# A change to a kernel

A Trainium2 kernel in Tile for eight cores. Each change is traced through the code before it is run; then its result is given, and at the end why.

## The inputs

From the reference program:

~~~python
D_MODEL = 1024
BATCH = 1
SEQ = 512
DEPTH = 1
MLA_HEADS = 8
MLA_Q_LORA = 256
MLA_KV_LORA = 256
MLA_NOPE = 64
MLA_ROPE = 32
MLA_V = 64
ROPE_THETA = 10000.0
DIL_PAIRS = ((128, 1), (512, 4), (2048, 16))
DIL_GROUPS = 3
DIL_HEADS_PER_GROUP = 4
DIL_HEAD_DIM = 128
DIL_HEADS = DIL_GROUPS * DIL_HEADS_PER_GROUP
MEM_LEN = 256
MEM_HEADS = 4
MEM_HEAD_DIM = 128
D_FF = 2816
N_BRANCHES = 3
Q_BLOCK = 128
EPS = 1e-5
ALPHA = (2 * DEPTH) ** 0.25
BETA = (8 * DEPTH) ** -0.25
MLA_OUT = MLA_HEADS * MLA_V
DIL_OUT = DIL_HEADS_PER_GROUP * DIL_HEAD_DIM
DIL_QKV = 3 * DIL_HEADS * DIL_HEAD_DIM
MEM_OUT = MEM_HEADS * MEM_HEAD_DIM
GATE_COLS = N_BRANCHES * D_MODEL
IN_SPLITS = (MLA_Q_LORA, MLA_KV_LORA, MLA_ROPE, DIL_QKV, MEM_OUT, GATE_COLS)
IN_COLS = MLA_Q_LORA + MLA_KV_LORA + MLA_ROPE + DIL_QKV + MEM_OUT + GATE_COLS
kernel_name = "hybrid_gated_mla_dilated_mem_encoder"
_first_inputs = setup_float32
_narrow_inputs = setup_float32
~~~

The reference program's inputs, by name, type and shape, before any split over the cores:

~~~text
x: bfloat16 [1, 512, 1024]
mem: bfloat16 [1, 256, 1024]
w_in: bfloat16 [1, 1024, 8736]
mla_q_norm: bfloat16 [1, 256]
mla_kv_norm: bfloat16 [1, 256]
w_uq: bfloat16 [1, 256, 768]
w_ukv: bfloat16 [1, 256, 1024]
w_mem_kv: bfloat16 [1, 1024, 1024]
w_br_mla: bfloat16 [1, 512, 1024]
w_br_dil: bfloat16 [1, 512, 1024]
w_br_mem: bfloat16 [1, 512, 1024]
w_o: bfloat16 [1, 1024, 1024]
ffn1_w_gate: bfloat16 [1, 1024, 2816]
ffn1_w_up: bfloat16 [1, 1024, 2816]
ffn1_w_down: bfloat16 [1, 2816, 1024]
ffn2_w_gate: bfloat16 [1, 1024, 2816]
ffn2_w_up: bfloat16 [1, 1024, 2816]
ffn2_w_down: bfloat16 [1, 2816, 1024]
ln1_g: bfloat16 [1, 1024]
ln1_b: bfloat16 [1, 1024]
ln2_g: bfloat16 [1, 1024]
ln2_b: bfloat16 [1, 1024]
ln3_g: bfloat16 [1, 1024]
ln3_b: bfloat16 [1, 1024]
~~~

## The kernel

This version passes the check below. Parts that the changes do not touch are left out, as marked.

~~~python
import contextlib
import numpy as np
import ml_dtypes
import concourse.bass as bass
from concourse import mybir
BF = mybir.dt.bfloat16
F32, FR = mybir.dt.float32, mybir.dt.float32r
I32 = mybir.dt.int32
AF = mybir.ActivationFunctionType
OP = mybir.AluOpType
AX = mybir.AxisListType
GROUPS = [list(range(8))]
ALPHA = 2.0 ** 0.25
EPS = 1e-5
CORE = ("core_a", "core_b", "hbm")
def input_shard_spec():
    return {
        "ffn1_w_gate": (None, None, CORE),
        "ffn1_w_up": (None, None, CORE),
        "ffn1_w_down": (None, CORE, None),
        "ffn2_w_gate": (None, None, CORE),
        "ffn2_w_up": (None, None, CORE),
        "ffn2_w_down": (None, CORE, None),
        "w_uq": (None, None, CORE),
        "w_ukv": (None, None, CORE),
    }
def _rope():
    pos = np.arange(512, dtype=np.float32)
    inv = (1.0 / (10000.0 ** (np.arange(0, 32, 2, dtype=np.float32) / 32))).astype(np.float32)
    ang = pos[:, None] * inv[None, :]
    cos, sin = np.cos(ang).T, np.sin(ang).T
    return np.concatenate([cos, cos, -sin, sin], 0).astype(np.float32)
# ... lines 33 to 35 left out
    scale = np.float32(96.0 ** -0.5)
# ... lines 37 to 55 left out
    sl = (2.0 ** (-8.0 * np.arange(1, 13, dtype=np.float32) / 12)).reshape(3, 4)
# ... lines 57 to 61 left out
def kernel(tc, ins, outs):
    nc = tc.nc
    V, S, G, PE, SP = nc.vector, nc.scalar, nc.gpsimd, nc.tensor, nc.sync
# ... lines 65 to 75 left out
    SYNC = mybir.DependencyInfo(mybir.DependencyClass.Sync, mybir.DependencyReason.DATA)
    with contextlib.ExitStack() as es:
        W = es.enter_context(tc.sbuf_pool(name="wts", bufs=1))
        A = es.enter_context(tc.sbuf_pool(name="acts", bufs=1))
        T = es.enter_context(tc.sbuf_pool(name="tmp", bufs=2))
        P = es.enter_context(tc.psum_pool(name="ps", bufs=1))
        es.enter_context(tc.manual_schedule())
        def mmp(shape=(128, 512), dt=F32, name="mm"):
            return P.tile(list(shape), dt, name=name, tag="mm", bufs=4)
        def accp(shape=(128, 512), dt=F32, name="acc"):
            return P.tile(list(shape), dt, name=name, tag="acc", bufs=2)
        def tpp(shape=(128, 1024), dt=BF, name="tp"):
            return P.tile(list(shape), dt, name=name, tag="tp", bufs=1)
        def stp(shape=(128, 512), dt=F32, name="st"):
            return P.tile(list(shape), dt, name=name, tag="st", bufs=1)
        def mm(o, lhsT, rhs, start, stop, **k):
            return PE.matmul(o, lhsT=lhsT, rhs=rhs, start=start, stop=stop, **k)
        def evac(eng, o, i, scale=None):
            if eng == "V":
                if scale is None:
                    return V.tensor_copy(o, i)
                return V.tensor_scalar(out=o, in0=i, scalar1=scale, scalar2=None, op0=OP.mult)
            if scale is None:
                return S.copy(o, i)
            return S.activation(o, i, AF.Copy, scale=scale)
        wsrc = W.tile([128, 512], BF, name="wsrc")
        V.memset(wsrc[:], 1.0)
        epst = W.tile([128, 1], F32, name="epst")
        V.memset(epst[:], EPS)
        def preload(func):
            d = T.tile([128, 1], F32, name="preload")
            S.activation(d[:], epst[:], func)
        def warm(n, cols=512):
            ps = mmp(name="warm")
            for i in range(n):
                mm(ps[:, :cols], wsrc[:, 0:128], wsrc[:, :cols], True, True)
        hold = []
        def load(o, i, **k):
            d = SP.dma_start(out=o, in_=i, **k)
            while hold:
                tc.add_manual_dep(d.ins, hold.pop().ins.name, SYNC)
            return d
        kp = "(k p) f -> p k f"
        x_nat = W.tile([128, 4, 1024], BF, name="x_nat", tag="xw")
        xv = ins["x"][0].rearrange("(t p) d -> p t d", p=128)
        wg1 = W.tile([128, 8, 352], BF, name="wg1", tag="wg")
        wu1 = W.tile([128, 8, 352], BF, name="wu1", tag="wu")
        cst = W.tile([128, 3, 128], BF, name="cst")
        ident, ones_d, ones_c = (cst[:, i, :] for i in range(3))
# ... lines 125 to 138 left out
        def load_down(i):
            wd = W.tile([128, 3, 1024], BF, name=f"wd{i}", tag="wd")
            src = ins[f"ffn{i}_w_down"][0]
            load(wd[:, 0:2, :], src[0:256, :].rearrange("(m p) d -> p m d", p=128))
            load(wd[0:96, 2, :], src[256:352, :])
            return wd
        wd1 = load_down(1)
        load(cst[:, 1:3, :], consts_d[:, 1:3, :])
        xo_nat = A.tile([64, 1024], BF, name="xo_nat")
        load(xo_nat[:], ins["x"][0].rearrange("(j r) d -> r j d", r=8)[bass.ds(pid, 1), :, :])
        eyea = W.tile([128, 128], F32, name="eyea")
        load(eyea[:], eyea_d[:])
        lnt = W.tile([128, 6, 8], BF, name="lnt")
        ln_nat = W.tile([48, 128], BF, name="ln_nat")
        win = ins["w_in"][0].rearrange("(k p) c -> p k c", k=8)
        wdil = W.tile([128, 8, 9, 128], BF, name="wdil", tag="dw")
        dilv = win[:, :, 544:5152].rearrange("p k (g h c) -> p k g h c", g=9, h=4)
        def load_dil(*gs):
            for g in gs:
                load(wdil[:, :, g, :], dilv[:, :, g, bass.ds(head, 1), :])
# ... lines 159 to 162 left out
        rs_in = [A.tile([128, 8, 8, 32], BF, name=f"rsin{h}") for h in range(2)]
        rs_out = [A.tile([128, 8, 8, 32], BF, name=f"rsout{h}") for h in range(2)]
        h1own = A.tile([128, 2, 8, 32], BF, name="h1own")
        h1all = A.tile([128, 2, 8, 8, 32], BF, name="h1all")
        CH = ((0, 32), (32, 64))
        h2own = [A.tile([128, 8, b - a], BF, name=f"h2own{a}") for a, b in CH]
# ... lines 169 to 171 left out
        c_own = A.tile([128, 5, 64], BF, name="c_own")
        c_all = A.tile([128, 8, 5, 64], BF, name="c_all")
        g_in = [A.tile([128, 8, 3, 32], BF, name=f"g_in{c}") for c in range(2)]
        g_all = [A.tile([128, 8, 3, 32], BF, name=f"g_all{c}") for c in range(2)]
        x_in = [A.tile([128, 8, 3, 32], BF, name=f"x_in{c}") for c in range(2)]
        x_all = [A.tile([128, 8, 3, 32], BF, name=f"x_all{c}") for c in range(2)]
        f_in = [A.tile([128, 256], BF, name=f"f_in{a}") for a, b in CH]
# ... lines 179 to 181 left out
        sems = list(cc.sems)
        def xchg(o, i, acquire=None, **kw):
            sem = sems.pop(0)
            inc = cc.remote_dma_broadcast_einops(o, i, remote_sem=sem, **kw)
            cc.wait_inc(sem, inc, acquire=[o if acquire is None else acquire])
        xT = W.tile([128, 8, 2, 8, 32], BF, name="xT", tag="xtw")
        def transpose_x(t, hs=(0, 1)):
            for h in hs:
                tp = P.tile([128, 4, 16, 8], BF, name="tpx", tag=("acc", "tp", "st", "acc")[2 * (t % 2) + h], bufs=(2, 1, 1, 2)[2 * (t % 2) + h])
                for d in range(4):
                    PE.transpose(tp[:, d], x_nat[:, t, 128 * (4 * h + d):128 * (4 * h + d) + 128], ident)
                evac("VS"[(h + t) % 2], xT[:, 4 * h:4 * h + 4, t // 2, :, 16 * (t % 2):16 * (t % 2) + 16].rearrange("p d r j -> p d j r"), tp[:])
        class Ffn:
            def __init__(f, n, rhs, wg, wu, wd, rin, rout):
                f.n, f.rhs, f.w, f.wd, f.rin, f.rout = n, rhs, (wg, wu), wd, rin, rout
                f.hT = T.tile([128, 3, 8 * n], BF, name="hT")
                f.vv = []
            def gates(f):
# ... lines 200 to 205 left out
                for m in range(3):
                    k = 128 if m < 2 else 96
                    th = T.tile([128, 8 * f.n], F32, name="th")
                    S.activation(th[:k], f.ps[m][:k, 0, :], AF.Tanh, scale=0.5)
                    vv = T.tile([128, 8 * f.n], F32, name="vv", bufs=3)
                    V.scalar_tensor_tensor(out=vv[:k], in0=th[:k], scalar=1.0, in1=f.ps[m][:k, 0, :], op0=OP.add, op1=OP.mult)
                    f.vv.append(vv)
            def up(f, m, act=True):
                k = 128 if m < 2 else 96
                ps = f.ps[m]
                for dt in range(8):
                    mm(ps[:k, 1, :], f.w[1][:, dt, 128 * m:128 * m + k], f.rhs(dt), dt == 0, dt == 7)
                if act:
                    f.act(m)
            def up_all(f):
                for d0 in (0, 4):
                    for m in range(3):
                        k = 128 if m < 2 else 96
                        for dt in range(d0, d0 + 4):
                            mm(f.ps[m][:k, 1, :], f.w[1][:, dt, 128 * m:128 * m + k], f.rhs(dt), dt == 0, dt == 7)
                for m in range(3):
                    f.act(m)
            def act(f, m):
                k = 128 if m < 2 else 96
                V.tensor_tensor(out=f.hT[:k, m, :], in0=f.vv[m][:k], in1=f.ps[m][:k, 1, :], op=OP.mult)
            def down(f, engs, mids={}):
                def part(ps, c, o, ms):
                    for m in ms:
                        k = 128 if m < 2 else 96
                        mm(ps[:, o, :, :], f.wd[:k, m, 128 * c:128 * c + 128], f.hT[:k, m, :], m == 0, m == 2)
# ... lines 236 to 251 left out
                return last
        def rs_start(res, nd=8, pool=None):
            acc = (pool or accp)((128, nd, 32))
            mm(acc[:], eyea[:], res, True, False)
            return acc
        def rs_sum(acc, rout, start=False):
            for r in range(8):
                mm(acc[:], ident, rout[:, r], start and r == 0, r == 7)
        def rs_tree(rout, res):
            t4 = T.tile([128, 4, 8, 32], F32, name="t4", tag="sb", bufs=1)
            y = T.tile([128, 8, 32], F32, name="yt", bufs=1)
            def half(eng, d):
                for o, a, b in ((t4[:, :, d], rout[:, 0:4, d], rout[:, 4:8, d]), (t4[:, 0:2, d], t4[:, 0:2, d], t4[:, 2:4, d]), (t4[:, 0, d], t4[:, 0, d], t4[:, 1, d])):
                    eng.tensor_tensor(out=o, in0=a, in1=b, op=OP.add)
            def last():
                V.scalar_tensor_tensor(out=y[:], in0=res, scalar=ALPHA, in1=t4[:, 0], op0=OP.mult, op1=OP.add)
            return y, half, last
        class Ln:
            def __init__(f, idx, pieces=1):
                f.idx, f.n, f.np = idx, 32, 0
                f.t1 = T.tile([128, 8, 32], F32, name="ln_t1")
                f.ysq = T.tile([128, 8, 32], BF, name="ysq")
                f.ybf = T.tile([128, 8, 32], BF, name="ybf")
                f.nd = 8 // pieces
            def add(f, y, psum=True, eng=V):
                sl = slice(f.nd * f.np, f.nd * f.np + f.nd)
                f.np += 1
                f.y = y
                if psum:
                    V.tensor_copy(f.t1[:, sl], y)
                    f.y, y = f.t1[:], f.t1[:, sl]
                S.activation(f.ysq[:, sl], y, AF.Square)
                eng.tensor_copy(f.ybf[:, sl], y)
            def stats(f):
                f.st = stp((128, 2, f.n))
                for k, src in enumerate((f.ybf, f.ysq)):
                    for dt in range(8):
                        mm(f.st[:, k, :], ones_d, src[:, dt, :], dt == 0, dt == 7)
            def finish(f, outv):
                f.part1()
                f.part2()
                f.scale()
                return f.shift(outv)
            def part1(f, pool=False):
                n = f.n
                var = T.tile([128, n], F32, name="var")
                musq = T.tile([128, n], F32, name="musq")
                f.rstd = T.tile([128, n], F32, name="rstd")
                parts = ((V, slice(0, 4)), (G, slice(4, 8))) if pool else ((V, slice(0, 8)),)
                S.activation(musq[:], f.st[:, 0, :], AF.Square)
                for i, (_, sl) in enumerate(parts):
                    V.tensor_tensor(out=f.t1[:, sl], in0=f.y[:, sl], in1=f.bc(f.st[:, 0, :])[:, sl], op=OP.subtract)
                    if i == 0:
                        V.scalar_tensor_tensor(out=var[:], in0=f.st[:, 1, :], scalar=EPS, in1=musq[:], op0=OP.add, op1=OP.subtract)
                S.activation(f.rstd[:], var[:], AF.Sqrt)
                for eng, sl in parts:
                    eng.tensor_tensor(out=f.t1[:, sl], in0=f.t1[:, sl], in1=f.gb(0)[:, sl], op=OP.mult)
            def part2(f):
                V.reciprocal(f.rstd[:], f.rstd[:])
            def bc(f, a):
                return a.unsqueeze(1).to_broadcast([128, 8, f.n])
            def gb(f, k):
                return lnt[:, 2 * f.idx + k, :].unsqueeze(2).to_broadcast([128, 8, f.n])
            def scale(f, sl=slice(0, 8), eng=V):
                eng.tensor_tensor(out=f.t1[:, sl], in0=f.t1[:, sl], in1=f.bc(f.rstd[:])[:, sl], op=OP.mult)
            def shift(f, outv, sl=slice(0, 8), eng=V):
                return eng.tensor_tensor(out=outv, in0=f.t1[:, sl], in1=f.gb(1)[:, sl], op=OP.add)
            def copy32(f, out32):
                G.tensor_tensor(out=out32, in0=f.t1[:], in1=f.gb(1), op=OP.add)
        class LnTok:
            def __init__(f):
                f.ysq = T.tile([128, 8, 32], BF, name="ysq")
                f.ybf = T.tile([128, 8, 32], BF, name="ybf")
                f.tp = tpp((128, 2, 128))
                f.st = stp((128, 2, 32))
                f.stt = T.tile([128, 2, 32], F32, name="stt")
            def add(f, y, d0, nd):
                sl = slice(d0, d0 + nd)
                V.tensor_copy(f.ybf[:, sl], y)
                S.activation(f.ysq[:, sl], f.ybf[:, sl], AF.Square)
            def stats(f):
                for k, src in enumerate((f.ybf, f.ysq)):
                    if k:
                        for dt in range(8):
                            q, e = dt // 2, dt % 2
                            PE.transpose(f.tp[32 * q:32 * q + 32, e, :], f.ybf[:, dt, :], ident)
                    for dt in range(8):
                        mm(f.st[:, k, :], ones_d, src[:, dt, :], dt == 0, dt == 7)
            def part1(f):
                nv = T.tile([128, 1], F32, name="nvar")
                f.rstd = T.tile([128, 1], F32, name="rstd1")
                f.t1 = T.tile([128, 256], F32, name="ln_t1")
                V.transpose(out=f.stt[:].rearrange("p k t -> p (k t)"), in_=f.st[:].rearrange("p k t -> p (k t)"))
                m = f.stt[:, 0, 0:1]
                V.scalar_tensor_tensor(out=nv[:], in0=m, scalar=m, in1=f.stt[:, 1, 0:1], op0=OP.mult, op1=OP.subtract)
                S.activation(f.rstd[:], nv[:], AF.Sqrt, bias=epst[:], scale=-1.0)
                V.scalar_tensor_tensor(out=f.t1[:], in0=f.tp[:].rearrange("p a b -> p (a b)"), scalar=m, in1=gbt[:, 0, :], op0=OP.subtract, op1=OP.mult)
                V.reciprocal(f.rstd[:], f.rstd[:])
            def store(f, c, q0, nq):
                ps = slice(32 * q0, 32 * (q0 + nq))
                V.scalar_tensor_tensor(out=f_in[c][ps], in0=f.t1[ps], scalar=f.rstd[ps, 0:1], in1=gbt[ps, 1, :], op0=OP.mult, op1=OP.add)
                f.send(c, q0, nq)
            def send(f, c, q0, nq):
                ps = slice(32 * q0, 32 * (q0 + nq))
                xchg(f_all[c][ps], f_in[c][ps], repeat="R t f -> S t R f")
                SP.dma_start(out=ov[c, q0:q0 + nq], in_=f_all[c][ps])
        ov = out[0].rearrange("(h j r) (q d) -> h q j r d", h=2, r=8, q=4)
        gbt = W.tile([128, 2, 256], BF, name="gbt")
        h1f = A.tile([128, 8, 64], F32, name="h1f")
        h2f = [A.tile([128, 8, b - a], F32, name=f"h2f{a}") for a, b in CH]
        xoT = A.tile([128, 8, 64], F32, name="xoT")
# ... lines 363 to 371 left out
        rsA = fA.down("VSVVS")
        tp = tpp((128, 8, 64))
        for dt in range(8):
            PE.transpose(tp[:, dt, :], xo_nat[:, 128 * dt:128 * dt + 128], ident[0:64, 0:64])
        V.tensor_copy(xoT[:], tp[:])
        fB = Ffn(32, lambda dt: xT[:, dt, 1], wg1, wu1, wd1, [rs_in[1][:]], [rs_out[1][:]])
        fB.gates()
        preload(AF.Sqrt)
        accA = accp((128, 8, 32))
        rs_sum(accA, rs_out[0][:], True)
        yA = T.tile([128, 8, 32], F32, name="yt", bufs=1)
        V.scalar_tensor_tensor(out=yA[:], in0=xoT[:, :, 0:32], scalar=ALPHA, in1=accA[:], op0=OP.mult, op1=OP.add)
        lnA = Ln(0)
        lnA.add(yA[:], psum=False)
        tp = tpp((128, 48))
        PE.transpose(tp[:], ln_nat[:], ident[0:48, 0:48])
        V.tensor_copy(lnt[:].rearrange("p a k -> p (a k)"), tp[:])
        fB.up(0)
        lnA.stats()
        lnA.part1()
        fB.up(1)
        lnA.part2()
        lnA.scale()
        fB.up(2)
        h1A = lnA.shift(h1own[:, 0])
# ... lines 397 to 399 left out
        accB = rs_start(xoT[:, :, 32:64])
        hold.append(rsA)
        wmq = W.tile([128, 8, 128], BF, name="wmq")
        load_dil(1, 2)
        load(wmq[:], win[:, :, 5152:5664].rearrange("p k (h c) -> p k h c", h=4)[:, :, bass.ds(head, 1), :])
        load_dil(4, 5)
        hold.append(h1A)
        mem_nat = A.tile([128, 2, 1024], BF, name="mem_nat")
        load(mem_nat[:], ins["mem"][0].rearrange("(m p) d -> p m d", p=128))
        hold.append(rsB)
        wc = W.tile([128, 8, 576], BF, name="wc", tag="cw")
        load(wc[:, 0:4, 0:544], win[:, 0:4, 0:544])
        load(wc[:, 4:8, 0:544], win[:, 4:8, 0:544])
        cng = W.tile([128, 4], BF, name="cng")
        load(cng[:, 0:2], ins["mla_q_norm"][0].rearrange("(k p) -> p k", p=128), allow_slow_non_contiguous=True)
        load(cng[:, 2:4], ins["mla_kv_norm"][0].rearrange("(k p) -> p k", p=128), allow_slow_non_contiguous=True)
        kcs = W.tile([128, 64], F32, name="kcs")
        load(kcs[64:128, :], kown_d[bass.ds(pid, 1), :, :])
        lm = W.tile([128, 64], F32, name="lm")
        load(lm[64:128, :], lmat_d[64:128, :])
        wgt = W.tile([128, 8, 384], BF, name="wgt")
        load(wgt[:], win[:, :, 5664:8736].rearrange("p k (r c) -> p k r c", r=8)[:, :, bass.ds(pid, 1), :])
        h1sel = A.tile([128, 2, 8, 2, 2, 32], BF, name="h1sel", tag="hs")
        qT = A.tile([128, 4, 2, 2, 64], BF, name="qT")
        kT = A.tile([128, 2, 2, 2, 2, 32], BF, name="kT")
        kv0T = A.tile([128, 2, 2, 256], BF, name="kv0T")
        v0 = A.tile([128, 4, 128], BF, name="v0")
        v12 = A.tile([128, 2, 2, 128], BF, name="v12")
        def select(hf):
            hv = h1all[:, hf].rearrange("p (u s b) d j -> p u s b d j", u=2, s=2)
            for u in range(2):
                V.tensor_copy(h1sel[:, :, :, hf, u, :], hv[:, u, bass.ds(half_v, 1), :, :, :].rearrange("p s b d j -> p (s b) d j"))
        def proj_kv0(hf, eng):
            pk = mmp((128, 2, 256))
            for k in range(2):
                for dt in range(8):
                    mm(pk[:, k, :], wdil[:, dt, 3 + 3 * k, :], h1all[:, hf, :, dt, :], dt == 0, dt == 7)
            evac(eng, kv0T[:, :, hf, :], pk[:])
        def proj_q(hf, pq, q):
            for dt in range(8):
                mm(pq[:, q, :], wdil[:, dt, q, :] if q < 3 else wmq[:, dt, :], h1sel[:, :, dt, hf].rearrange("p b u j -> p b (u j)"), dt == 0, dt == 7)
        def evac_q(hf, pq, eng):
            evac(eng, qT[:, :, hf], pq[:].rearrange("p q (b f) -> p q b f", b=2), scale=128.0 ** -0.5)
        def proj_k(hf, eng):
            pk = mmp((128, 2, 128))
            for g in range(2):
                for dt in range(8):
                    mm(pk[:, g, :], wdil[:, dt, 4 + g, :], h1sel[:, :, dt, hf].rearrange("p b u j -> p b (u j)"), dt == 0, dt == 7)
            evac(eng, kT[:, :, :, hf].rearrange("p q b u j -> p q b (u j)"), pk[:].rearrange("p q (b f) -> p q b f", b=2))
        def gate_mm(pg, hf, b, d0):
            for dt in range(d0, d0 + 4):
                mm(pg[:], wgt[:, dt, 128 * b:128 * b + 128], h1all[:, hf, :, dt, :], dt == 0, dt == 7)
        def gate_act(pg, hf, b):
            return lambda: S.activation(g_in[hf][:, :, b, :], pg[:], AF.Tanh, scale=0.5)
        def proj_gate(hf, b):
            pg = mmp((128, 8, 32))
            gate_mm(pg, hf, b, 0)
            gate_mm(pg, hf, b, 4)
            return gate_act(pg, hf, b)
        def send_g(hf):
            f = lambda t: t[:].rearrange("p s b j -> p s (b j)")
            xchg(f(g_all[hf]), f(g_in[hf]), rearrange="R p S f -> S p R f", acquire=g_all[hf][:])
        select(0)
        proj_kv0(0, "S")
        pq = mmp((128, 4, 128))
        proj_q(0, pq, 0)
        rs_sum(accB, rs_out[1][:])
# ... lines 467 to 480 left out
        memT = A.tile([128, 8, 256], BF, name="memT")
        for mt in range(2):
            for h in range(2):
                tp = P.tile([128, 4, 128], BF, name="tpm", tag="mm", bufs=4)
                for d in range(4):
                    PE.transpose(tp[:, d, :], mem_nat[:, mt, 128 * (4 * h + d):128 * (4 * h + d) + 128], ident)
                evac("SV"[mt], memT[:, 4 * h:4 * h + 4, 128 * mt:128 * mt + 128], tp[:])
        pc = stp((128, 5, 64))
        for t in range(5):
            k = 128 if t < 4 else 64
            o = pc[:, t, :] if t < 4 else pc[64:128, t, :]
            for dt in range(8):
                mm(o, wc[:, dt, 128 * t:128 * t + k], h1own[:, :, dt, :], dt == 0, dt == 7)
        c32 = A.tile([128, 4, 64], F32, name="c32")
        csq = A.tile([128, 4, 64], BF, name="csq")
        S.activation(csq[:], pc[:, 0:4, :], AF.Square)
        kt = A.tile([128, 64], F32, name="kt")
        V.tensor_tensor(out=kt[64:128, :], in0=pc[64:128, 4, :], in1=kcs[64:128, :], op=OP.mult)
        V.tensor_tensor(out=c32[:], in0=pc[:, 0:4, :], in1=cng[:].unsqueeze(2).to_broadcast([128, 4, 64]), op=OP.mult)
        pg0 = mmp((128, 8, 32))
        gate_mm(pg0, 0, 0, 0)
        pst = mmp((128, 3, 64))
        for q in range(2):
            for t in range(2):
                mm(pst[:, q, :], ones_c, csq[:, 2 * q + t, :], t == 0, t == 1)
        mm(pst[64:128, 2, :], lm[64:128, :], kt[64:128, :], True, True)
        gate_mm(pg0, 0, 0, 4)
        ga = [gate_act(pg0, 0, 0)]
        crs = A.tile([128, 128], F32, name="crs")
        S.activation(crs[:].rearrange("p (q j) -> p q j", q=2), pst[:, 0:2, :], AF.Sqrt, bias=epst[:])
        S.copy(c_own[64:128, 4, :], pst[64:128, 2, :])
        V.reciprocal(crs[:], crs[:])
        for q in range(2):
            cd = V.tensor_tensor(out=c_own[:, 2 * q:2 * q + 2, :], in0=c32[:, 2 * q:2 * q + 2, :],
                                 in1=crs[:, 64 * q:64 * q + 64].unsqueeze(1).to_broadcast([128, 2, 64]), op=OP.mult)
        xchg(c_all[:], c_own[:], repeat="R p t j -> S p R t j")
        hold.append(h1B)
        wuq = W.tile([128, 2, 128], BF, name="wuq")
        load(wuq[:, :, 0:96], ins["w_uq"][0].rearrange("(k p) c -> p k c", p=128))
        wukv = W.tile([128, 2, 128], BF, name="wukv")
        load(wukv[:], ins["w_ukv"][0].rearrange("(k p) c -> p k c", p=128))
        tqs = W.tile([128, 512], F32, name="tqs")
        load(tqs[:], tq_d[:])
        load_dil(7)
        hold.append(cd)
        load_dil(8)
        slp = W.tile([128, 4], F32, name="slp")
        load(slp[:], slopes_d[bass.ds(pid, 1), :, :])
        dists = W.tile([128, 2, 768], BF, name="dists")
        load(dists[:], dist_d[bass.ds(half, 1), :, :, :])
        wmem = W.tile([128, 8, 2, 128], BF, name="wmem")
        memv = ins["w_mem_kv"][0].rearrange("(k p) (t h c) -> p k t h c", k=8, t=2, h=4)
        for t in range(2):
            load(wmem[:, :, t, :], memv[:, :, t, bass.ds(head, 1), :])
        wbd = [W.tile([128, 4, 1024], BF, name="wbdil", tag="xtw"), W.tile([128, 4, 1024], BF, name="wbmem", tag="cw")]
        load(wbd[0][:], ins["w_br_dil"][0].rearrange("(h p) c -> p h c", p=128))
        load(wbd[1][:], ins["w_br_mem"][0].rearrange("(h p) c -> p h c", p=128))
        wbm = W.tile([128, 4, 1024], BF, name="wbm", tag="xw")
        load(wbm[:], ins["w_br_mla"][0].rearrange("(h p) c -> p h c", p=128))
        wo = W.tile([128, 8, 1024], BF, name="wo", tag="dw")
        wov = ins["w_o"][0].rearrange("(k p) c -> p k c", p=128)
        ga += [proj_gate(0, 1), proj_gate(0, 2)]
        preload(AF.Tanh)
        for g in ga:
            g()
        send_g(0)
        select(1)
        proj_kv0(1, "S")
        G.tensor_copy(wuq[:, :, 96:112], wuq[:, :, 80:96])
        G.tensor_copy(wuq[:, :, 112:128], wuq[:, :, 64:80])
        qx = A.tile([128, 512], FR, name="qx")
        kx = A.tile([128, 512], FR, name="kx")
        vx = A.tile([128, 4, 2, 64], BF, name="vx")
        ps = mmp()
        for k in range(2):
            mm(ps[:], wuq[:, k, :], c_all[:, :, k, :], k == 0, k == 1)
        rj = lambda t, c: t[:].rearrange("p (r c j) -> p r c j", r=8, c=2)[:, :, c]
        for c in range(2):
            V.tensor_tensor(out=qx[:, 256 * c:256 * c + 256].rearrange("p (r j) -> p r j", r=8), in0=rj(ps, c), in1=rj(tqs, c), op=OP.mult)
        ps = mmp()
        for k in range(2):
            mm(ps[0:64, :], wukv[:, k, 0:64], c_all[:, :, 2 + k, :], k == 0, k == 1)
        S.copy(kx[0:64, :], ps[0:64, :])
        V.tensor_copy(kx[64:128, :].rearrange("p (r j) -> p r j", r=8), c_all[64:128, :, 4, :])
        ps = mmp((128, 4, 64))
        for t in range(4):
            for e in range(2):
# ... lines 568 to 571 left out
        kmT = A.tile([128, 256], BF, name="kmT")
        vm = A.tile([128, 2, 128], BF, name="vm")
        bias = A.tile([128, 2, 768], F32, name="bias")
        class Mla:
            def __init__(f, c, t):
                f.c, f.t = c, t
            def s1(f):
                f.ps = mmp()
                mm(f.ps[:], qx[:, 256 * f.c + 128 * f.t:256 * f.c + 128 * f.t + 128], kx[:], True, True)
            def s2(f):
                nm = T.tile([128, 1], F32, name="nm")
                V.tensor_reduce(out=nm[:], in_=f.ps[:], axis=AX.X, op=OP.max, negate=True)
                f.pr = T.tile([128, 512], BF, name="pr", bufs=3)
                f.den = T.tile([128, 1], F32, name="den", bufs=3)
                S.activation(f.pr[:], f.ps[:], AF.Exp, bias=nm[:], accum_out=f.den[:])
            def s4(f):
                rd = T.tile([128, 1], F32, name="rd")
                V.reciprocal(rd[:], f.den[:])
                V.tensor_scalar(out=f.pr[:], in0=f.pr[:], scalar1=rd[:], scalar2=None, op0=OP.mult)
            def s5(f, eng="S"):
                tp = tpx((128, 4, 128))
                for k in range(4):
                    PE.transpose(tp[:, k, :], f.pr[:, 128 * k:128 * k + 128], ident)
                f.pT = T.tile([128, 4, 128], BF, name="pT")
                evac(eng, f.pT[:], tp[:])
            def s7(f):
                po = accp((128, 128))
                for k in range(4):
                    mm(po[:], vx[:, k].rearrange("p e c -> p (e c)"), f.pT[:, k, :], k == 0, k == 3)
                f.last = S.activation(x_in[f.c][:, 4 * f.t:4 * f.t + 4, 2, :], po[:].rearrange("p (r j) -> p r j", r=4), AF.Copy, scale=slp[:, 3:4])
        class Dil:
            def __init__(f, c):
                f.c = c
            def s1(f):
                c = f.c
                f.ps0, f.ps1 = mmp(), mmp()
                q = lambda g: qT[:, g, c].rearrange("p b f -> p (b f)")
                mm(f.ps0[:], q(0), kv0T[:, 0].rearrange("p h f -> p (h f)"), True, True)
                for g in range(2):
                    for b in range(2):
                        mm(f.ps1[64 * b:64 * b + 64, 128 * g:128 * g + 128], qT[:, 1 + g, c, b], kT[:, g, b].rearrange("p h u j -> p (h u j)"), True, True)
                mm(f.ps1[:, 256:512], q(3), kmT[:], True, True)
            def s2(f):
                c = f.c
                sb = T.tile([128, 768], F32, name="sb", bufs=1)
                mx = T.tile([128, 4], F32, name="mx")
                nx = T.tile([128, 2], F32, name="nx")
                V.tensor_tensor_reduce(out=sb[:, 0:512], in0=f.ps0[:], in1=bias[:, c, 0:512], scale=1.0, scalar=-3.0e38, op0=OP.add, op1=OP.max, accum_out=mx[:, 0:1])
                V.tensor_tensor_reduce(out=sb[:, 512:768], in0=f.ps1[:, 0:256], in1=bias[:, c, 512:768], scale=1.0, scalar=mx[:, 0:1], op0=OP.add, op1=OP.max, accum_out=mx[:, 1:2])
                V.tensor_reduce(out=nx[:, 1:2], in_=f.ps1[:, 256:512], axis=AX.X, op=OP.max, negate=True)
                V.tensor_scalar(out=nx[:, 0:1], in0=mx[:, 1:2], scalar1=-1.0, scalar2=None, op0=OP.mult)
                f.pr = T.tile([128, 1024], BF, name="prd")
                f.den = T.tile([128, 2], F32, name="dend")
                S.activation(f.pr[:, 0:768], sb[:], AF.Exp, bias=nx[:, 0:1], accum_out=f.den[:, 0:1])
                S.activation(f.pr[:, 768:1024], f.ps1[:, 256:512], AF.Exp, bias=nx[:, 1:2], accum_out=f.den[:, 1:2])
            def s4(f):
                rd = T.tile([128, 2], F32, name="rdd")
                V.reciprocal(rd[:], f.den[:])
                V.tensor_scalar(out=f.pr[:, 0:768], in0=f.pr[:, 0:768], scalar1=rd[:, 0:1], scalar2=None, op0=OP.mult)
                V.tensor_scalar(out=f.pr[:, 768:1024], in0=f.pr[:, 768:1024], scalar1=rd[:, 1:2], scalar2=None, op0=OP.mult)
            def s5(f):
                tp = tpx((128, 8, 128))
                for k in range(8):
                    PE.transpose(tp[:, k, :], f.pr[:, 128 * k:128 * k + 128], ident)
                f.pT = T.tile([128, 8, 128], BF, name="pTd")
                evac("V", f.pT[:], tp[:])
            def s7(f):
                po = accp((128, 2, 2, 2, 32))
                dil = po[:, 0].rearrange("p b u j -> p b (u j)")
                for k in range(4):
                    mm(po[:, 0], v0[:, k, :], f.pT[:, k, :], k == 0, False)
                for b in range(2):
                    for k in range(2):
                        mm(dil[:, b], v12[:, b, k, :], f.pT[:, 4 + k, 64 * b:64 * b + 64], False, b == 1 and k == 1)
                for k in range(2):
                    mm(po[:, 1], vm[:, k, :], f.pT[:, 6 + k, :], k == 0, k == 1)
                xv = x_in[f.c][:].rearrange("p (u s b) x j -> p u s b x j", u=2, s=2)
                for x in range(2):
                    f.last = evac("V", xv[:, :, bass.ds(half_v, 1), :, x, :].rearrange("p u s b j -> p (u s) b j"), po[:, x].rearrange("p b u j -> p u b j"), scale=0.5)
        def send_x(c):
            f = lambda t: t[:].rearrange("p s x j -> p s (x j)")
            xchg(f(x_all[c]), f(x_in[c]), rearrange="R p S f -> S p R f", acquire=x_all[c][:])
        def fill_gate(b):
            proj_gate(1, b)()
            if b == 2:
                send_g(1)
        def fill_q():
            pq = mmp((128, 4, 128))
            for q in range(4):
                proj_q(1, pq, q)
            evac_q(1, pq, "V")
        def fill_k():
            proj_k(1, "V")
            tp = mmp((128, 4, 128), BF)
            for k in range(4):
                PE.transpose(tp[:, k, :], kv0T[:, 1, k // 2, 128 * (k % 2):128 * (k % 2) + 128], ident)
            evac("V", v0[:], tp[:])
        def fill_v12():
            for b in range(2):
                pv = mmp((128, 2, 128))
                for dt in range(8):
                    mm(pv[:].rearrange("p g c -> p (g c)"), h1sel[:, b, dt].rearrange("p h u j -> p (h u j)"), wdil[:, dt, 7:9, :], dt == 0, dt == 7)
                evac("V", v12[:, b], pv[:])
        def fill_bias():
            for g, (lo, hi) in enumerate(((0, 512), (512, 640), (640, 768))):
                S.activation(bias[:, :, lo:hi], dists[:, :, lo:hi], AF.Copy, scale=slp[:, g:g + 1])
        def fill_mem_kv():
            ps = mmp()
            for dt in range(8):
                mm(ps[:, 0:256], wmem[:, dt, 0, :], memT[:, dt, :], dt == 0, dt == 7)
            for mt in range(2):
                for dt in range(8):
                    mm(ps[:, 256 + 128 * mt:384 + 128 * mt], memT[:, dt, 128 * mt:128 * mt + 128], wmem[:, dt, 1, :], dt == 0, dt == 7)
            evac("V", kmT[:], ps[:, 0:256])
            evac("S", vm[:], ps[:, 256:512].rearrange("p (m c) -> p m c", m=2))
        tpi = [0]
        def tpx(shape):
            tpi[0] += 1
            return P.tile(list(shape), BF, name="tpa", tag=("tp", "st")[tpi[0] % 2], bufs=1)
        fill_bias()
        for c in range(2):
            G.memset(x_in[c][:], 0.0)
        gy = [A.tile([128, 2, 8, 32], F32, name=f"gy{c}", tag=("hs", f"gy{c}")[c]) for c in range(2)]
        mrg = [A.tile([128, 8, 32], BF, name=f"mrg{c}") for c in range(2)]
        asel = [A.tile([128, 4, 2, 32], BF, name=f"asel{c}") for c in range(2)]
        msel = [A.tile([128, 4, 32], BF, name=f"msel{c}") for c in range(2)]
        def pick(c):
            G.tensor_copy(asel[c][:], x_all[c][:].rearrange("p (h s) x j -> p h s x j", s=2)[:, :, bass.ds(srcs_g, 1), 0:2, :].rearrange("p h s x j -> p h (s x) j"))
            mv = x_all[c][:, :, 2, :].rearrange("p (h e) j -> p h e j", e=2)
            G.tensor_tensor(out=msel[c][:], in0=mv[:, :, 0, :], in1=mv[:, :, 1, :], op=OP.add)
        def branch(w, src, pool):
            ps = pool((128, 8, 32))
            for c in range(8):
                for h in range(4):
                    mm(ps[:, c, :], w[:, h, 128 * c:128 * c + 128], src[:, h], h == 0, h == 3)
            return ps
        def branches(c, pools):
            return [branch(w, src, p) for w, src, p in zip((wbd[0], wbd[1], wbm), (asel[c][:, :, 0], asel[c][:, :, 1], msel[c]), pools)]
        def gating(c, ps):
            gv = g_all[c][:].rearrange("p r k j -> p (r k) j").rearrange("p (b d) j -> p b d j", b=3)
            y = gy[c]
            gated = lambda o, b, p: V.scalar_tensor_tensor(out=o, in0=gv[:, b], scalar=1.0, in1=p[:], op0=OP.add, op1=OP.mult)
            gated(y[:, 0], 1, ps[0])
            yield
            gated(y[:, 1], 2, ps[1])
            yield
            V.tensor_tensor(out=y[:, 0], in0=y[:, 0], in1=y[:, 1], op=OP.add)
            gated(y[:, 1], 0, ps[2])
            V.tensor_tensor(out=mrg[c][:], in0=y[:, 0], in1=y[:, 1], op=OP.add)
            yield
        def w_out(c, acc, d0, n):
            for dt in range(n):
                for ct in range(8):
                    mm(acc[:, dt, :], wo[:, ct, 128 * (d0 + dt):128 * (d0 + dt) + 128], mrg[c][:, ct], False, dt == n - 1 and ct == 7)
        MA0, MA1, DA, MB0, DB, MB1 = Mla(0, 0), Mla(0, 1), Dil(0), Mla(1, 0), Dil(1), Mla(1, 1)
        def start(it):
            it.s1()
            it.s2()
        fill_k()
        start(MA0)
        fill_v12()
        start(MA1)
        MA0.s4()
        MA1.s4()
        fill_mem_kv()
        MA0.s5()
        MA1.s5()
        start(DA)
        fill_q()
        DA.s4()
        MA0.s7()
        MA1.s7()
        fill_gate(0)
        DA.s5()
        start(MB0)
        DA.s7()
        send_x(0)
        pick(0)
        DB.s1()
        MB0.s4()
        DB.s2()
        start(MB1)
        MB0.s5("V")
        fill_gate(1)
        bA = branches(0, (mmp, accp, mmp))
        gA = gating(0, bA)
        next(gA)
        DB.s4()
        MB1.s4()
        MB0.s7()
        next(gA)
        DB.s5()
        next(gA)
        fill_gate(2)
        MB1.s5()
        DB.s7()
        acc2 = [rs_start(h1f[:, 4 * h:4 * h + 4, 0:32], 4, mmp) for h in range(2)]
        MB1.s7()
        load(wo[:, 0:2, :], wov[:, 0:2, :])
        hold.append(DA.last)
        load(wo[:, 2:4, :], wov[:, 2:4, :])
        load(wo[:, 4:8, :], wov[:, 4:8, :])
        wg2 = W.tile([128, 8, 352], BF, name="wg2", tag="wg")
        wu2 = W.tile([128, 8, 352], BF, name="wu2", tag="wu")
        load(wg2[:], ins["ffn2_w_gate"][0].rearrange(kp, k=8))
        send_x(1)
        pick(1)
        hold.append(MB1.last)
        load(wu2[:], ins["ffn2_w_up"][0].rearrange(kp, k=8))
        preload(AF.Sqrt)
        l2 = [Ln(1, 2), Ln(1)]
        for h in range(2):
            w_out(0, acc2[h], 4 * h, 4)
            l2[0].add(acc2[h][:])
        warm(1)
        l2[0].stats()
        acc21 = rs_start(h1f[:, :, 32:64])
        bB = branches(1, (mmp, mmp, accp))
        l2[0].part1(True)
        l2[0].part2()
        for h in range(2):
            sl = slice(4 * h, 4 * h + 4)
            l2[0].scale(sl)
            h2A = l2[0].shift(h2own[0][:, sl], sl)
            xchg(h2all[:, 0, :, sl], h2own[0][:, sl], repeat="R p d j -> S p R d j")
        hold.append(h2A)
        wd2 = load_down(2)
        for k, nm in enumerate(("ln3_g", "ln3_b")):
            for q in range(4):
                load(gbt[32 * q:32 * q + 32, k, :], ins[nm][0][256 * q:256 * q + 256].unsqueeze(0).to_broadcast([32, 256]))
        l2[0].copy32(h2f[0][:])
        preload(AF.Tanh)
        for _ in gating(1, bB):
            pass
        F = [Ffn(32, lambda dt, c=c: h2all[:, c, :, dt, :], wg2, wu2, wd2,
                 [rs_in[0][:]] if c == 0 else split(rs_in[1]), [rs_out[0][:]] if c == 0 else split(rs_out[1])) for c in range(2)]
        o30 = A.tile([128, 8, 32], BF, name="o30")
        F[0].gates()
# ... lines 810 to 817 left out
        l2[1].part2()
        l2[1].scale()
        F[0].up(2)
        l2[1].shift(h2own[1][:])
# ... lines 822 to 825 left out
        preload(AF.Sqrt)
        y, half, last = rs_tree(rs_out[0][:], h2f[0][:])
        half(G, slice(4, 8))
        half(V, slice(0, 4))
        F[1].up(0)
        F[1].up(1)
        last()
        n0 = Ln(2)
        n0.add(y[:], psum=False, eng=G)
        F[1].up(2)
        F[1].down("SVSSS", {-1: lambda: (n0.stats(), n0.part1()), 0: n0.part2, 1: lambda: (n0.scale(), n0.shift(o30[:]))})
        accs = [rs_start(h2f[1][:, 4 * h:4 * h + 4], 4) for h in range(2)]
        n1 = LnTok()
        tp = mmp((128, 2, 128), BF)
        for dt in range(8):
            PE.transpose(tp[32 * (dt // 2):32 * (dt // 2) + 32, dt % 2, :], o30[:, dt, :], ident)
        V.tensor_copy(f_in[0][:], tp[:].rearrange("p a b -> p (a b)"))
        n1.send(0, 0, 4)
        for h in range(2):
# ... lines 845 to 851 left out
~~~

## The check

Each version is built for the chip and then run in the instruction-level simulator with its race detector on. The run must end, and the outputs must be finite and agree with the reference within bounds. A version can fail by a data race, a semaphore race, a deadlock, NaN or inf, wrong values, a read of memory that it has not written, or a refusal by the build. The simulator fills memory that was never written with NaN and refuses most reads of bytes that still belong to an earlier tile. Tile gives a tile its slot at its first write; tiles of one tag take their slots in the order in which the code first writes them, while other ready work may be reordered; a deadlock over slots is found when the kernel is built.

## Change 1, to the kernel above

~~~diff
--- before.py
+++ after.py
@@ -536,7 +536,8 @@
         load(wbd[0][:], ins["w_br_dil"][0].rearrange("(h p) c -> p h c", p=128))
         load(wbd[1][:], ins["w_br_mem"][0].rearrange("(h p) c -> p h c", p=128))
         wbm = W.tile([128, 4, 1024], BF, name="wbm", tag="xw")
-        load(wbm[:], ins["w_br_mla"][0].rearrange("(h p) c -> p h c", p=128))
+        wbmv = ins["w_br_mla"][0].rearrange("(h p) c -> p h c", p=128)
+        load(wbm[:, 0:2, :], wbmv[:, 0:2, :])
         wo = W.tile([128, 8, 1024], BF, name="wo", tag="dw")
         wov = ins["w_o"][0].rearrange("(k p) c -> p k c", p=128)
         ga += [proj_gate(0, 1), proj_gate(0, 2)]
@@ -610,31 +611,40 @@
                 for g in range(2):
                     for b in range(2):
                         mm(f.ps1[64 * b:64 * b + 64, 128 * g:128 * g + 128], qT[:, 1 + g, c, b], kT[:, g, b].rearrange("p h u j -> p (h u j)"), True, True)
-                mm(f.ps1[:, 256:512], q(3), kmT[:], True, True)
+            def s1m(f):
+                mm(f.ps1[:, 256:512], qT[:, 3, f.c].rearrange("p b f -> p (b f)"), kmT[:], True, True)
             def s2(f):
                 c = f.c
                 sb = T.tile([128, 768], F32, name="sb", bufs=1)
                 mx = T.tile([128, 4], F32, name="mx")
-                nx = T.tile([128, 2], F32, name="nx")
+                nx = T.tile([128, 1], F32, name="nx")
                 V.tensor_tensor_reduce(out=sb[:, 0:512], in0=f.ps0[:], in1=bias[:, c, 0:512], scale=1.0, scalar=-3.0e38, op0=OP.add, op1=OP.max, accum_out=mx[:, 0:1])
                 V.tensor_tensor_reduce(out=sb[:, 512:768], in0=f.ps1[:, 0:256], in1=bias[:, c, 512:768], scale=1.0, scalar=mx[:, 0:1], op0=OP.add, op1=OP.max, accum_out=mx[:, 1:2])
-                V.tensor_reduce(out=nx[:, 1:2], in_=f.ps1[:, 256:512], axis=AX.X, op=OP.max, negate=True)
-                V.tensor_scalar(out=nx[:, 0:1], in0=mx[:, 1:2], scalar1=-1.0, scalar2=None, op0=OP.mult)
+                V.tensor_scalar(out=nx[:], in0=mx[:, 1:2], scalar1=-1.0, scalar2=None, op0=OP.mult)
                 f.pr = T.tile([128, 1024], BF, name="prd")
                 f.den = T.tile([128, 2], F32, name="dend")
-                S.activation(f.pr[:, 0:768], sb[:], AF.Exp, bias=nx[:, 0:1], accum_out=f.den[:, 0:1])
-                S.activation(f.pr[:, 768:1024], f.ps1[:, 256:512], AF.Exp, bias=nx[:, 1:2], accum_out=f.den[:, 1:2])
-            def s4(f):
-                rd = T.tile([128, 2], F32, name="rdd")
-                V.reciprocal(rd[:], f.den[:])
-                V.tensor_scalar(out=f.pr[:, 0:768], in0=f.pr[:, 0:768], scalar1=rd[:, 0:1], scalar2=None, op0=OP.mult)
-                V.tensor_scalar(out=f.pr[:, 768:1024], in0=f.pr[:, 768:1024], scalar1=rd[:, 1:2], scalar2=None, op0=OP.mult)
+                S.activation(f.pr[:, 0:768], sb[:], AF.Exp, bias=nx[:], accum_out=f.den[:, 0:1])
+            def s2m(f):
+                nxm = T.tile([128, 1], F32, name="nxm")
+                V.tensor_reduce(out=nxm[:], in_=f.ps1[:, 256:512], axis=AX.X, op=OP.max, negate=True)
+                S.activation(f.pr[:, 768:1024], f.ps1[:, 256:512], AF.Exp, bias=nxm[:], accum_out=f.den[:, 1:2])
+            def s4(f, i=0):
+                sl = (slice(0, 768), slice(768, 1024))[i]
+                rd = T.tile([128, 1], F32, name="rdd")
+                V.reciprocal(rd[:], f.den[:, i:i + 1])
+                V.tensor_scalar(out=f.pr[:, sl], in0=f.pr[:, sl], scalar1=rd[:], scalar2=None, op0=OP.mult)
             def s5(f):
-                tp = tpx((128, 8, 128))
-                for k in range(8):
+                tp = tpx((128, 6, 128))
+                for k in range(6):
                     PE.transpose(tp[:, k, :], f.pr[:, 128 * k:128 * k + 128], ident)
-                f.pT = T.tile([128, 8, 128], BF, name="pTd")
+                f.pT = T.tile([128, 6, 128], BF, name="pTd")
                 evac("V", f.pT[:], tp[:])
+            def s5m(f):
+                tp = tpx((128, 2, 128))
+                for k in range(2):
+                    PE.transpose(tp[:, k, :], f.pr[:, 768 + 128 * k:896 + 128 * k], ident)
+                f.pTm = T.tile([128, 2, 128], BF, name="pTm")
+                evac("S", f.pTm[:], tp[:])
             def s7(f):
                 po = accp((128, 2, 2, 2, 32))
                 dil = po[:, 0].rearrange("p b u j -> p b (u j)")
@@ -644,7 +654,7 @@
                     for k in range(2):
                         mm(dil[:, b], v12[:, b, k, :], f.pT[:, 4 + k, 64 * b:64 * b + 64], False, b == 1 and k == 1)
                 for k in range(2):
-                    mm(po[:, 1], vm[:, k, :], f.pT[:, 6 + k, :], k == 0, k == 1)
+                    mm(po[:, 1], vm[:, k, :], f.pTm[:, k, :], k == 0, k == 1)
                 xv = x_in[f.c][:].rearrange("p (u s b) x j -> p u s b x j", u=2, s=2)
                 for x in range(2):
                     f.last = evac("V", xv[:, :, bass.ds(half_v, 1), :, x, :].rearrange("p u s b j -> p (u s) b j"), po[:, x].rearrange("p b u j -> p u b j"), scale=0.5)
@@ -668,13 +678,16 @@
             evac("V", v0[:], tp[:])
         def fill_v12():
             for b in range(2):
-                pv = mmp((128, 2, 128))
+                pv = accp((128, 2, 128))
                 for dt in range(8):
                     mm(pv[:].rearrange("p g c -> p (g c)"), h1sel[:, b, dt].rearrange("p h u j -> p (h u j)"), wdil[:, dt, 7:9, :], dt == 0, dt == 7)
                 evac("V", v12[:, b], pv[:])
-        def fill_bias():
+        def fill_bias(c, eng):
             for g, (lo, hi) in enumerate(((0, 512), (512, 640), (640, 768))):
-                S.activation(bias[:, :, lo:hi], dists[:, :, lo:hi], AF.Copy, scale=slp[:, g:g + 1])
+                if eng is S:
+                    S.activation(bias[:, c, lo:hi], dists[:, c, lo:hi], AF.Copy, scale=slp[:, g:g + 1])
+                else:
+                    eng.tensor_scalar(out=bias[:, c, lo:hi], in0=dists[:, c, lo:hi], scalar1=slp[:, g:g + 1], scalar2=None, op0=OP.mult)
         def fill_mem_kv():
             ps = mmp()
             for dt in range(8):
@@ -688,9 +701,10 @@
         def tpx(shape):
             tpi[0] += 1
             return P.tile(list(shape), BF, name="tpa", tag=("tp", "st")[tpi[0] % 2], bufs=1)
-        fill_bias()
+        fill_bias(0, S)
         for c in range(2):
             G.memset(x_in[c][:], 0.0)
+        fill_bias(1, G)
         gy = [A.tile([128, 2, 8, 32], F32, name=f"gy{c}", tag=("hs", f"gy{c}")[c]) for c in range(2)]
         mrg = [A.tile([128, 8, 32], BF, name=f"mrg{c}") for c in range(2)]
         asel = [A.tile([128, 4, 2, 32], BF, name=f"asel{c}") for c in range(2)]
@@ -729,48 +743,58 @@
             it.s2()
         fill_k()
         start(MA0)
+        start(MA1)
+        DA.s1()
         fill_v12()
-        start(MA1)
+        DA.s2()
         MA0.s4()
         MA1.s4()
         fill_mem_kv()
         MA0.s5()
         MA1.s5()
-        start(DA)
+        DA.s1m()
+        DA.s4()
+        DA.s5()
+        DA.s2m()
         fill_q()
-        DA.s4()
         MA0.s7()
         MA1.s7()
+        DA.s4(1)
+        MB0.s1()
+        DA.s5m()
         fill_gate(0)
-        DA.s5()
-        start(MB0)
         DA.s7()
         send_x(0)
         pick(0)
+        MB0.s2()
         DB.s1()
+        DB.s1m()
+        DB.s2()
+        fill_gate(1)
         MB0.s4()
-        DB.s2()
         start(MB1)
         MB0.s5("V")
-        fill_gate(1)
+        fill_gate(2)
+        DB.s2m()
+        DB.s4()
+        DB.s4(1)
+        DB.s5()
+        DB.s5m()
+        MB0.s7()
+        MB1.s4()
         bA = branches(0, (mmp, accp, mmp))
         gA = gating(0, bA)
         next(gA)
-        DB.s4()
-        MB1.s4()
-        MB0.s7()
         next(gA)
-        DB.s5()
-        next(gA)
-        fill_gate(2)
         MB1.s5()
         DB.s7()
         acc2 = [rs_start(h1f[:, 4 * h:4 * h + 4, 0:32], 4, mmp) for h in range(2)]
         MB1.s7()
-        load(wo[:, 0:2, :], wov[:, 0:2, :])
+        next(gA)
         hold.append(DA.last)
-        load(wo[:, 2:4, :], wov[:, 2:4, :])
-        load(wo[:, 4:8, :], wov[:, 4:8, :])
+        load(wbm[:, 2:4, :], wbmv[:, 2:4, :])
+        for h in range(2):
+            load(wo[:, :, 512 * h:512 * h + 512], wov[:, :, 512 * h:512 * h + 512])
         wg2 = W.tile([128, 8, 352], BF, name="wg2", tag="wg")
         wu2 = W.tile([128, 8, 352], BF, name="wu2", tag="wu")
         load(wg2[:], ins["ffn2_w_gate"][0].rearrange(kp, k=8))
~~~

### Trace

1. The hunks, in order.
   - wbm: the single load of `wbm` (W, tag "xw", [128,4,1024]) becomes `load(wbm[:, 0:2, :], ...)`, with a view `wbmv` kept for later.
   - Dil: `s1` loses the memory matmul, which becomes `s1m` on `ps1[:, 256:512]`. `s2` loses the memory max and Exp, which become `s2m` with a new tile `nxm`. `s4` takes an index. `s5` covers 6 blocks and a new `s5m` covers 2, into `pTm`. `s7` reads `f.pTm`.
   - fill_v12: `pv` moves from tag "mm" to tag "acc".
   - fill_bias: one c per call, on S or G.
   - The schedule is reordered. The rest of wbm is loaded late under a hold on `DA.last`. wo is loaded in two column halves.

2. Does splitting Dil leave any byte unwritten? `s2` writes `pr[:, 0:768]` and `den[:, 0:1]`; `s2m` writes `pr[:, 768:1024]` and `den[:, 1:2]`. `s4(0)` reads den column 0 and scales the first 768; `s4(1)` reads den column 1 and scales the rest. `s5` reads pr blocks 0 to 5, and `s5m` reads 768+128k to 896+128k for k = 0, 1, so up to 1024. For DA the order is s2, s1m, s4, s5, s2m, s4(1), s5m, s7. For DB it is s1, s1m, s2, s2m, s4, s4(1), s5, s5m, s7. Every read follows its write. In `s7`, `f.pT[:, 4 + k, ...]` ends at block 5, and pT has 6. This closes.

3. Is kmT written before `DA.s1m`? `fill_mem_kv()` comes before it and does `evac("V", kmT[:], ...)`. The late start matmul into ps1 clears has_written bits over its bank and quadrants but, per the Trainium skill's PSUM page, not data. The `ps1[:, 0:256]` groups are complete by then and are only read. This closes.

4. Can the "mm" ring (4 slots) close a cycle? First writes from fill_k on: proj_k pk 1, its tp 2, MA0 3, MA1 4, DA.ps0 5, DA.ps1 6, mem_kv 7, fill_q 8, MB0 9, gate(0) 10, DB.ps0 11, DB.ps1 12, gate(1) 13, MB1 14, gate(2) 15, branch dil 16, branch mla 17, acc2 18 and 19.
   - Tile n finds a free slot if tile n-4 and all before it are finished. For 5 and 6, 1 and 2 are both evacuated in fill_k. For 9, 5 is last read in DA.s2. For 10, 6 is last read in DA.s2m, which precedes fill_gate(0).
   - For 13, 9 is read in MB0.s2, already issued. For 15, 11 is read in DB.s2. For 16, 12 is read in DB.s2m, ahead of branches. For 17 it is 13; for 18 and 19, 14 and 15, all consumed earlier.
   No accessor of an older tile stands behind the write that needs its slot.

5. Tag "acc" (2 slots): pv0 1, pv1 2, MA0.s7 3, MA1.s7 4, DA.s7 5, MB0.s7 6, branch mem 7, DB.s7 8, MB1.s7 9. It is enough for tile 9 that 7 and all before it are finished: the second `next(gA)` reads 7, and two `next(gA)` stand before MB1.s7. For tile 8, 6 is evacuated inside MB0.s7. Each but 7 is evacuated in its own call. No cycle.

6. Are the new operands legal? `eng.tensor_scalar` on G takes SBUF dists, the SBUF pointer slp and SBUF bias, with no PSUM. `evac("S", f.pTm[:], tp[:])` has ScalarE read PSUM, which is allowed. The transposes write unit-step bf16 runs of even length. bias for c=0 comes from S and for c=1 from G, each ahead of its DA.s2 or DB.s2. SBUF growth is slight: pTm adds what pTd drops.

7. Slot moves: gy0 shares tag "hs" with h1sel and is first written at the first `next(gA)`; the last h1sel readers, fill_v12 and fill_q, precede it. wo takes wdil's "dw" slot at its first load, after the last wdil readers. The two column halves cover all 1024 columns before w_out. send_x(0), send_g(1), send_x(1) keep their order of `sems.pop(0)`. These close.

8. Who writes `wbm[:, 2:4, :]` before its first read? The early load writes only h = 0, 1. The reader is `branch(wbm, msel[c], pool)`, with `for h in range(4): mm(ps[:, c, :], w[:, h, 128 * c:128 * c + 128], src[:, h], h == 0, h == 3)`.
   - First trip c=0: h=0 and h=1 read loaded bytes; h=2 reads `wbm[:, 2, 0:128]`, h=3 reads `wbm[:, 3, 0:128]`. A middle trip, c=4, reads columns 512:640 of the same two blocks; the last, c=7, 896:1024.
   - `branches` is a list comprehension, so all three branches are traced at `bA = branches(0, (mmp, accp, mmp))`.

9. Where is the second load? `load(wbm[:, 2:4, :], wbmv[:, 2:4, :])` stands after `MB1.s7()`, the third `next(gA)` and `hold.append(DA.last)`, so well after `bA`. Dependencies follow code order, so the load is a write after those reads and must wait for the PE matmuls. It cannot supply them. `hold` only adds a wait to that load.

10. Does another write fill those bytes? The slot held `x_nat`, an earlier tile of tag "xw". wbm takes the slot at its first write, the half load; blocks 2 and 3 then hold x_nat's old bytes and nothing under wbm's name. Each block is 1024 bf16, 2048 bytes, so 4096 bytes per partition are stale. The printed lines write wbm only in the two loads. `branches(1, ...)` comes after the second load and reads whole data; only c=0 is affected.

11. Forecast: ring orders, operands and splits close, so nothing is expected to stop the build. The fault that is certain on every schedule is the branch matmul with h=2 in `bA`, reading half of wbm before its load. It should be refused as a read of bytes still belonging to the earlier tile, before any wrong value could be compared.

Verdict before the run: it reads memory that it has not written, or goes out of bounds (chance of passing: 3 in 100).

### Result

The version read memory that it had not written, or went out of bounds.

~~~text
concourse.bass_interp.WorkerFailure: Worker process crashed during simulation: 1 (exit code 1), 2 (exit code 1), 3 (exit code 1), 4 (exit code 1), 5 (exit code 1), 6 (exit code 1), 7 (exit code 1)
Worker 1 raised RuntimeError: Attempt to read data for sbuf tensor wbm_763 (id: 98) accessed memory that's potentially conflicting with
- x_nat_112 (line 119, id: 8)
(The other workers' errors are in this exception's `raised`, and on stderr.)
~~~

## Trying a fix

Steps 8 to 10 found this fault. The message's `wbm_763` is the tile whose blocks 2 and 3 `bA` reads too early, and `x_nat_112` (line 119, id 8) is the earlier "xw" tile. The second half load must precede `bA`; its hold on `DA.last` can stay.

~~~diff
--- before.py
+++ after.py
@@ -767,4 +767,6 @@
         send_x(0)
         pick(0)
+        hold.append(DA.last)
+        load(wbm[:, 2:4, :], wbmv[:, 2:4, :])
         MB0.s2()
         DB.s1()
@@ -792,6 +794,4 @@
         MB1.s7()
         next(gA)
-        hold.append(DA.last)
-        load(wbm[:, 2:4, :], wbmv[:, 2:4, :])
         for h in range(2):
             load(wo[:, :, 512 * h:512 * h + 512], wov[:, :, 512 * h:512 * h + 512])
~~~

Both halves of `wbm` are now written ahead of `bA`, so all four `h` blocks are loaded and its matmuls wait for them. `DA.last` is set by `DA.s7()` just before, and nothing it needs stands behind the new load on SP, so the hold closes no cycle. No tile is added and ring orders stay. The remaining risk is a second fault in the reordered schedule that this read stopped the run from reaching. Chance of passing: 88 in 100.

The patched version passed the check.

The pass confirms that `bA` lacked the load of blocks 2 and 3, and that no second fault stopped the reordered schedule; the patched version was not run on a chip. The patch cures the fault and keeps the split and the hold on `DA.last`. It gives up only the place of that half load after `MB1.s7()`; the `wo` halves stay there. No run tested the hold alone. Other places would mend it too: the half load may stand anywhere before `bA`, and the single load of the kernel before the change also writes all four blocks in time; neither was run with this schedule.

## Why change 1 failed

The rule that decides is that a read finds only what earlier code wrote; it comes from the code and the check's statement. Before the change, one load wrote all four blocks of `wbm` ahead of `branches`. That the reader is the branch matmul of h = 2 is likely, since no instruction is named.

A chip would be harmed: the matmuls would multiply by old `x` values, giving wrong c = 0 outputs with no error (not run).

The trace in hindsight. Steps 8 to 10 decided it: the h loop, the place of `bA` before the second load, and the inherited "xw" slot. The result confirms the tensor pair and the kind of refusal. Step 7's "gy0 shares tag "hs" with h1sel and is first written at the first `next(gA)`; the last h1sel readers, fill_v12 and fill_q, precede it" is right, and step 6's "pTm adds what pTd drops" holds too: 2 blocks of 128 against 8 less 6. Recounted, the "mm" ring of 19 tiles and the "acc" ring of 9 stand. Steps 4 and 5 on the rings are borne out by the failing run: a deadlock over slots is found when the kernel is built, and this version reached simulation; the patched version keeps that order of first writes and passed.

To carry over. When one load of a weight tile is split and a part moved later, find the first instruction that reads the moved part, here inside a helper that traces all branches at once, and check that the load stands before it in the code.
